# A change to a kernel

A Trainium2 kernel in raw Bass for eight cores. Each change is traced through the code before it is run; then its result is given, and at the end why.

## The reference

~~~python
import functools
import jax, jax.numpy as jnp
from jax import lax
import numpy as np
D_MODEL = 2048
BATCH = 4
SEQ = 2048
DEPTH = 1
DEC_BATCH = 128
DEC_SEQ = 8
PAST_LEN = 16384
PAGE_SIZE = 128
ATTN_WIDTH = D_MODEL // 2
CONV_CH = D_MODEL - ATTN_WIDTH
HEAD_DIM = 64
N_HEADS = ATTN_WIDTH // HEAD_DIM
N_KV_HEADS = max(1, N_HEADS // 4)
GROUP = N_HEADS // N_KV_HEADS
KV_WIDTH = N_KV_HEADS * HEAD_DIM
WINDOW = 128
BLOCK = 128
CONV_K = 3
D_FF = ((8 * D_MODEL // 3 + 255) // 256) * 256
IN_WIDTH = ATTN_WIDTH + 2 * KV_WIDTH + 3 * CONV_CH
SPLITS = [ATTN_WIDTH, ATTN_WIDTH + KV_WIDTH, ATTN_WIDTH + 2 * KV_WIDTH,
          ATTN_WIDTH + 2 * KV_WIDTH + CONV_CH, ATTN_WIDTH + 2 * KV_WIDTH + 2 * CONV_CH]
EPS = 1e-6
NEG = -1e30
kernel_name = "hymba_swa_sink_shortconv_convffn_step"
def _rmsnorm(x, g):
    xf = x.astype(jnp.float32)
    y = xf * lax.rsqrt(jnp.mean(xf * xf, axis=-1, keepdims=True) + EPS) * g.astype(jnp.float32)
    return y.astype(x.dtype)
def _alibi_slopes():
    h = jnp.arange(1, N_HEADS + 1, dtype=jnp.float32)
    return jnp.exp2(-8.0 * h / N_HEADS).reshape(N_KV_HEADS, GROUP)
def _sink_attend(q, k, v, dist, valid, sinks):
    s = jnp.einsum('...qkgd,...skd->...kgqs', q, k,
                   preferred_element_type=jnp.float32) * (HEAD_DIM ** -0.5)
    slopes = _alibi_slopes()[:, :, None, None]
    s = jnp.where(valid, s - slopes * dist, NEG)
    sink = sinks.astype(jnp.float32).reshape(N_KV_HEADS, GROUP)[:, :, None]
    m = jnp.maximum(jnp.max(s, axis=-1), sink)
    p = jnp.exp(s - m[..., None])
    denom = jnp.sum(p, axis=-1) + jnp.exp(sink - m)
    w = (p / denom[..., None]).astype(v.dtype)
    return jnp.einsum('...kgqs,...skd->...qkgd', w, v)
def _attend_prompt(q, k, v, sinks):
    b, t = q.shape[:2]
    nb = t // BLOCK
    qb = q.reshape(b, nb, BLOCK, N_KV_HEADS, GROUP, HEAD_DIM)
    def with_prev(a):
        a = a.reshape(b, nb, BLOCK, N_KV_HEADS, HEAD_DIM)
        prev = jnp.concatenate([jnp.zeros_like(a[:, :1]), a[:, :-1]], axis=1)
        return jnp.concatenate([prev, a], axis=2)
    qi = jnp.arange(BLOCK)[:, None]
    kj = jnp.arange(2 * BLOCK)[None, :]
    dist = qi - kj + BLOCK
    key_pos = jnp.arange(nb)[:, None, None] * BLOCK + kj[None] - BLOCK
    valid = (dist >= 0) & (dist <= WINDOW) & (key_pos >= 0)
    out = _sink_attend(qb, with_prev(k), with_prev(v), dist.astype(jnp.float32),
                       valid[:, None, None], sinks)
    return out.reshape(b, t, ATTN_WIDTH)
def _attend_sample(q, k, v, sinks, k_buf, v_buf):
    b, t = q.shape[:2]
    kk = jnp.concatenate([k_buf.astype(k.dtype), k], axis=1)
    vv = jnp.concatenate([v_buf.astype(v.dtype), v], axis=1)
    qi = jnp.arange(t)[:, None]
    kj = jnp.arange(WINDOW + t)[None, :]
    dist = qi + WINDOW - kj
    valid = (dist >= 0) & (dist <= WINDOW)
    out = _sink_attend(q.reshape(b, t, N_KV_HEADS, GROUP, HEAD_DIM), kk, vv,
                       dist.astype(jnp.float32), valid, sinks)
    return out.reshape(b, t, ATTN_WIDTH)
def _causal_dwconv(u, prev, w):
    t = u.shape[1]
    ext = jnp.concatenate([prev.astype(u.dtype), u], axis=1)
    out = w[0] * ext[:, 0:t]
    for j in range(1, CONV_K):
        out = out + w[j] * ext[:, j:j + t]
    return out, ext[:, t:]
def _layer(x, attend_fn, conv_prev, ffn_prev, g_attn_norm, w_in, attn_sinks, conv_w,
           g_out_attn, g_out_conv, w_out, g_ffn_norm, w_gate, w_up, ffn_conv_w, ffn_conv_b, w_down):
    b, t, _ = x.shape
    h = _rmsnorm(x, g_attn_norm)
    q, k, v, gate_b, gate_c, u_in = jnp.split(h @ w_in, SPLITS, axis=-1)
    k = k.reshape(b, t, N_KV_HEADS, HEAD_DIM)
    v = v.reshape(b, t, N_KV_HEADS, HEAD_DIM)
    attn = attend_fn(q, k, v, attn_sinks)
    conv_out, conv_state = _causal_dwconv(gate_c * u_in, conv_prev, conv_w)
    sconv = gate_b * conv_out
    mixed = jnp.concatenate([_rmsnorm(attn, g_out_attn), _rmsnorm(sconv, g_out_conv)], axis=-1)
    x = x + mixed @ w_out
    h = _rmsnorm(x, g_ffn_norm)
    a, ffn_state = _causal_dwconv(h @ w_gate, ffn_prev, ffn_conv_w)
    x = x + (jax.nn.silu(a + ffn_conv_b) * (h @ w_up)) @ w_down
    return x, k, v, conv_state, ffn_state
def setup_inputs(seed: int = 0) -> dict:
    key = jax.random.key(seed)
    ks = jax.random.split(key, 24)
    f32 = jnp.float32
    nrm = lambda k, shape, s=1.0: (jax.random.normal(k, shape, f32) * s).astype(f32)
    gain = lambda k, shape: 1.0 + 0.02 * jax.random.normal(k, shape, f32)
    return {
        "x_prompt": nrm(ks[0], (BATCH, SEQ, D_MODEL)),
        "x_sample": nrm(ks[1], (DEC_BATCH, DEC_SEQ, D_MODEL)),
        "cache_k_window": nrm(ks[2], (DEPTH, DEC_BATCH, WINDOW, N_KV_HEADS, HEAD_DIM)),
        "cache_v_window": nrm(ks[3], (DEPTH, DEC_BATCH, WINDOW, N_KV_HEADS, HEAD_DIM)),
        "state_conv": nrm(ks[4], (DEPTH, DEC_BATCH, CONV_K - 1, CONV_CH)),
        "state_ffn_conv": nrm(ks[5], (DEPTH, DEC_BATCH, CONV_K - 1, D_FF)),
        "g_attn_norm": gain(ks[6], (DEPTH, D_MODEL)),
        "w_in": nrm(ks[7], (DEPTH, D_MODEL, IN_WIDTH), D_MODEL ** -0.5),
        "attn_sinks": nrm(ks[8], (DEPTH, N_HEADS), 0.5),
        "conv_w": nrm(ks[9], (DEPTH, CONV_K, CONV_CH), CONV_K ** -0.5),
        "g_out_attn": gain(ks[10], (DEPTH, ATTN_WIDTH)),
        "g_out_conv": gain(ks[11], (DEPTH, CONV_CH)),
        "w_out": nrm(ks[12], (DEPTH, D_MODEL, D_MODEL), D_MODEL ** -0.5),
        "g_ffn_norm": gain(ks[13], (DEPTH, D_MODEL)),
        "w_gate": nrm(ks[14], (DEPTH, D_MODEL, D_FF), D_MODEL ** -0.5),
        "w_up": nrm(ks[15], (DEPTH, D_MODEL, D_FF), D_MODEL ** -0.5),
        "ffn_conv_w": nrm(ks[16], (DEPTH, CONV_K, D_FF), CONV_K ** -0.5),
        "ffn_conv_b": nrm(ks[17], (DEPTH, D_FF), 0.01),
        "w_down": nrm(ks[18], (DEPTH, D_FF, D_MODEL), D_FF ** -0.5),
        "g_final": gain(ks[19], (D_MODEL,)),
    }
def reference(x_prompt, x_sample, cache_k_window, cache_v_window, state_conv, state_ffn_conv,
              g_attn_norm, w_in, attn_sinks, conv_w, g_out_attn, g_out_conv, w_out,
              g_ffn_norm, w_gate, w_up, ffn_conv_w, ffn_conv_b, w_down, g_final):
    yp, ys = x_prompt, x_sample
    bp = x_prompt.shape[0]
    kwp, vwp, cvp, ffp = [], [], [], []
    kws, vws, cvs, ffs = [], [], [], []
    for l in range(DEPTH):
        w = (g_attn_norm[l], w_in[l], attn_sinks[l], conv_w[l], g_out_attn[l], g_out_conv[l],
             w_out[l], g_ffn_norm[l], w_gate[l], w_up[l], ffn_conv_w[l], ffn_conv_b[l], w_down[l])
        conv0 = jnp.zeros((bp, CONV_K - 1, CONV_CH), yp.dtype)
        ffn0 = jnp.zeros((bp, CONV_K - 1, D_FF), yp.dtype)
        yp, kp, vp, cp, fp = _layer(yp, _attend_prompt, conv0, ffn0, *w)
        kwp.append(kp[:, -WINDOW:])
        vwp.append(vp[:, -WINDOW:])
        cvp.append(cp)
        ffp.append(fp)
        att_s = functools.partial(_attend_sample, k_buf=cache_k_window[l], v_buf=cache_v_window[l])
        ys, k_s, v_s, c_s, f_s = _layer(ys, att_s, state_conv[l], state_ffn_conv[l], *w)
        kws.append(jnp.concatenate([cache_k_window[l].astype(k_s.dtype), k_s], axis=1)[:, -WINDOW:])
        vws.append(jnp.concatenate([cache_v_window[l].astype(v_s.dtype), v_s], axis=1)[:, -WINDOW:])
        cvs.append(c_s)
        ffs.append(f_s)
    y_prompt = _rmsnorm(yp, g_final)
    y_sample = _rmsnorm(ys, g_final)
    return (y_prompt, y_sample,
            jnp.stack(kwp), jnp.stack(vwp), jnp.stack(cvp), jnp.stack(ffp),
            jnp.stack(kws), jnp.stack(vws), jnp.stack(cvs), jnp.stack(ffs))
~~~

## The kernel

This version passes the check below. Parts that the changes do not touch are left out, as marked.

~~~python
import numpy as np
from contextlib import ExitStack
import concourse.bass as bass
import concourse.mybir as mybir
from concourse.bass_utils import run_bass_kernel_spmd
F32 = mybir.dt.float32
BF16 = mybir.dt.bfloat16
F16 = mybir.dt.float16
ALU = mybir.AluOpType
AF = mybir.ActivationFunctionType
AX = mybir.AxisListType
_ESZ = {F32: 4, BF16: 2, F16: 2}
# ... lines 13 to 16 left out
NC = 1154
# ... lines 18 to 21 left out
    __slots__ = ("eng", "fn", "deps", "dmadeps", "sig", "semval", "dma", "dsem", "dval", "prev_same_sem", "vc")
class Tracker:
# ... lines 24 to 38 left out
    def regions(self, ap):
# ... lines 40 to 47 left out
        ps, pn = pat[0]
# ... lines 49 to 58 left out
        while len(dims) > 1:
            st, cnt = dims[0]
# ... lines 61 to 65 left out
        ext = sum((c - 1) * abs(s) for s, c in dims)
        return [(name, p0, p0 + pn, s * esz, (s + ext + 1) * esz) for s in starts]
    def add(self, eng, fn, reads, writes, dma=None):
        op = _Op()
        op.eng = eng
# ... lines 71 to 86 left out
        for (name, p0, p1, b0, b1) in rregs:
# ... lines 88 to 91 left out
        for (name, p0, p1, b0, b1) in wregs:
# ... lines 93 to 102 left out
        for (name, p0, p1, b0, b1) in rregs:
# ... lines 104 to 149 left out
    def emit(self):
# ... lines 151 to 156 left out
        def wait(eng, sem, val):
            key = (eng, id(sem))
# ... lines 159 to 162 left out
        for op in self.ops:
            eng = op.eng
            need = []
            for e, j in op.deps.items():
                need.append((self.csem[e], self.ops[j].semval))
            for j in op.dmadeps:
                p = self.ops[j]
                need.append((p.dsem, p.dval))
            if op.dma is not None and op.prev_same_sem is not None:
                p = self.ops[op.prev_same_sem]
                need.append((p.dsem, p.dval))
# ... lines 174 to 192 left out
    def dma(self, q, out, in_, after=(), wr=()):
        eo = self.eobj[q]
        return self.add(q, lambda: eo.dma_start(out=out, in_=in_), [in_, *after], [out, *wr], dma=q)
    def mm(self, out, lhsT, rhs, start=True, stop=True, skip=False):
        nc = self.nc
        kw = {"skip_group_check": True} if skip else {}
        return self.add("pe", lambda: nc.tensor.matmul(out, lhsT, rhs, start=start, stop=stop, **kw), [lhsT, rhs], [out])
# ... lines 200 to 202 left out
    def act(self, out, in_, func, bias=None, scale=1.0, accum_out=None):
        nc = self.nc
        kw = {}
        rd = [in_]
        if bias is not None:
            kw["bias"] = bias
            if not isinstance(bias, (int, float)):
                rd.append(bias)
        if not isinstance(scale, (int, float)):
            rd.append(scale)
        kw["scale"] = scale
        wr = [out]
        if accum_out is not None:
            kw["accum_out"] = accum_out
            wr.append(accum_out)
        return self.add("act", lambda: nc.scalar.activation(out=out, in_=in_, func=func, **kw), rd, wr)
    def tt(self, eng, out, in0, in1, op):
        eo = self.eobj[eng]
        return self.add(eng, lambda: eo.tensor_tensor(out=out, in0=in0, in1=in1, op=op), [in0, in1], [out])
    def ts(self, eng, out, in0, s1, s2, op0, op1=None):
# ... lines 223 to 232 left out
    def stt(self, eng, out, in0, scalar, in1, op0, op1):
        eo = self.eobj[eng]
        rd = [in0, in1]
        if not isinstance(scalar, (int, float)):
            rd.append(scalar)
        return self.add(eng, lambda: eo.scalar_tensor_tensor(out=out, in0=in0, scalar=scalar, in1=in1, op0=op0, op1=op1), rd, [out])
    def copy(self, eng, out, in_):
        if eng == "act":
            nc = self.nc
            return self.add("act", lambda: nc.scalar.copy(out=out, in_=in_), [in_], [out])
        eo = self.eobj[eng]
        return self.add(eng, lambda: eo.tensor_copy(out=out, in_=in_), [in_], [out])
# ... lines 245 to 253 left out
V_GA, V_GF, V_GOC, V_CW, V_FW, V_FB, V_GN, V_N = 0, 16, 32, 40, 64, 196, 240, 256
# ... lines 255 to 266 left out
C_GA = C_SH + 16
# ... lines 268 to 271 left out
O_ONE = 1024
# ... lines 273 to 278 left out
O_Z = O_P + 74864
assert O_BC + 2688 <= O_WR and O_C + 9472 <= O_WR
TY = [(0, 258), (258, 514), (514, 770), (770, 1026), (1026, 1282)]
VT = [(0, 2)] + [(2 + 128 * i, 130 + 128 * i) for i in range(9)] + [(1154, 1282)]
# ... lines 283 to 296 left out
DSL = ((("U", 0), ("C", 0)), (("B", 0), ("U", 1)), (("Q", 4), ("Q", 5)), (("C", 1), ("B", 1)), (("Q", 6), ("Q", 7)),
# ... lines 298 to 300 left out
def build_nc(same_engine_sync=True):
    nc = bass.Bass("TRN2", target_bir_lowering=False)
    with ExitStack() as es:
        T = Tracker(nc, es, same_engine_sync=same_engine_sync)
# ... lines 305 to 325 left out
        x2_d = nc.dram_tensor("x2s", [16, 128, NC], F32).ap()
# ... lines 327 to 341 left out
        psall = es.enter_context(nc.psum_tensor("psb", [128, 4096], F32))
        psb = [psall[:, 512 * i:512 * i + 512] for i in range(8)]
        def V(off, shape, dt=F32):
            n = 1
            for s in shape:
                n *= s
            nb = n * _ESZ[dt]
            assert off % 4 == 0 and nb % 4 == 0 and off + nb <= ARENA_BYTES, (off, shape)
            a = arena[:, off // 4:(off + nb) // 4]
            if dt != F32:
                a = a.bitcast(dt)
            if len(shape) == 2:
                a = a.rearrange("p (a b) -> p a b", a=shape[0])
            elif len(shape) == 3:
                a = a.rearrange("p (a b c) -> p a b c", a=shape[0], b=shape[1])
            elif len(shape) == 4:
                a = a.rearrange("p (a b c d) -> p a b c d", a=shape[0], b=shape[1], c=shape[2])
            return a
# ... lines 360 to 367 left out
        onesf = V(O_ONE, [128])
# ... lines 369 to 371 left out
        def col(o):
            return cfv(o, 1)
# ... lines 374 to 405 left out
        mixedT = V(O_Z, [16, NC], F16)
        assert O_H2 == O_Z + 36928
        O_E = O_H2
        accB = V(O_H2 + 8192, [NC])
# ... lines 410 to 414 left out
        aS = V(O_H2 + 52696, [128])
# ... lines 416 to 431 left out
        def wput(i, dst, src, after=()):
# ... lines 433 to 454 left out
        def h_in(t, q):
            a, b = TY[t]
            W = b - a
# ... lines 458 to 469 left out
        def ssum(t, q):
            W = TY[t][1] - TY[t][0]
            T.mm(psb[7][:, 0:W], onesf, sqx[q % 2][:, 0, 0:W], start=(q == 0), stop=(q == 3))
        def rstd1(t):
            W = TY[t][1] - TY[t][0]
# ... lines 475 to 512 left out
        def v_ps(i, bk):
            c0, c1 = VT[i]
            o = 0 if i < 3 else 256 * ((i + 1) % 2)
            return psb[bk[i if i < 3 else 0]][0:c1 - c0, o:o + 256]
        def vq(t, q, bk):
            for i in v_tiles(t):
                c0, c1 = VT[i]
                for k in range(4 * q, 4 * q + 4):
                    T.mm(v_ps(i, bk), hT[:, k, c0:c1], wk(1, k, 0, 256), start=(k == 0), stop=(k == 15), skip=True)
        def v_post(t, bk):
            for i in v_tiles(t):
                c0, c1 = VT[i]
# ... lines 525 to 529 left out
        def v_task(t):
            bk = [rb()]
            for i in v_tiles(t):
                c0, c1 = VT[i]
# ... lines 534 to 536 left out
        def q_mm(qc, t, si, bank, k0=0, k1=16):
# ... lines 538 to 552 left out
        def osum(t, o_):
            W = OW[t]
# ... lines 555 to 557 left out
        def osums(t, n0=0, n1=4):
# ... lines 559 to 639 left out
        T.copy("dve", identh, ident)
        T.tt("dve", ST, ST, cfv(C_SK, 16), ALU.add)
        T.act(ST, ST, AF.Exp)
        T.tt("dve", SH, cfv(C_SH, 16), cfv(C_SK, 16), ALU.add)
        T.act(SH, SH, AF.Exp)
        T.tt("dve", STs.rearrange("p (c t) -> p c t", c=8), STs.rearrange("p (c t) -> p c t", c=8),
             bc_mid(cfv(C_SF, 8), 8), ALU.add)
        T.act(STs, STs, AF.Exp)
        T.dma("sp", goab, goa_d.partition_broadcast(128))
        abank = {"i": 0}
        def ab2():
            b = 4 + 2 * (abank["i"] % 2)
            abank["i"] += 1
            return b
        def load_cache(pr):
            T.dma("pool", KTs, ckt_d[pr].rearrange("p (a b) -> p a b", a=16))
            T.dma("pool", Vc.rearrange("p a b -> p (a b)"), cvt_d[pr])
        def att_S(pr, G, g):
            b0 = ab2()
            for op in range(2):
                for bl in range(2):
                    n = 2 * G + bl + 1
                    q0 = 2 + 128 * (n - 1)
                    k0 = 130 + 128 * (n - 1) - 128 * op
                    for half in range(2):
                        pb = 64 * half
                        T.mm(psb[b0 + half][:, (op * 2 + bl) * 128:(op * 2 + bl + 1) * 128],
                             KT[pb:pb + 64, pr, k0:k0 + 128], mixedT[pb:pb + 64, 4 * pr + g, q0 - 0:q0 + 128])
            def exps():
                for half in range(2):
                    h = 8 * pr + 4 * half + g
                    for op in range(2):
                        T.act(Ef_(half, g)[:, op * 256:op * 256 + 256],
                              psb[b0 + half][:, op * 256:op * 256 + 256], AF.Exp,
                              bias=col((C_BO if op == 0 else C_BP) + h), scale=0.125)
            def masks():
                m = cb[:, B_MF:B_MF + 512] if G == 0 else cb[:, B_M:B_M + 512]
                for half in range(2):
                    T.tt("dve", Ef_(half, g), Ef_(half, g), m, ALU.mult)
            return exps, masks
        def Ef_(half, g):
            return V(O_E + (half * 4 + g) * 1024, [512], BF16)
        ai = {"i": 0}
        def att_PV(pr, G, bl):
            n = 2 * G + bl + 1
            b0 = ab2()
            for g in range(4):
                for half in range(2):
                    j = 2 * pr + half
                    for op in range(2):
                        oo = psb[b0 + half][:, g * 65:g * 65 + 65]
                        lt = Ef_(half, g)[:, (op * 2 + bl) * 128:(op * 2 + bl + 1) * 128]
                        vt = n + 1 - op
                        T.mm(oo, lt, vtm[:, vt, j * 65:(j + 1) * 65], start=(op == 0), stop=(op == 1), skip=True)
            i_ = ai["i"] % 2
            ai["i"] += 1
            c0 = 2 + 128 * (n - 1)
            A_ = mixedT[:, 4 * pr:4 * pr + 4, c0:c0 + 128]
            def fin():
                for half in range(2):
                    dn = den[:, i_ * 8 + half * 4:i_ * 8 + half * 4 + 4]
                    v = psb[b0 + half][:, 0:260].rearrange("p (g d) -> p g d", g=4)
                    T.tt("dve", dn, v[:, :, 64], ST[:, 8 * pr + 4 * half:8 * pr + 4 * half + 4], ALU.add)
                    T.recip(dn, dn)
                    T.tt("dve", A_[:, :, 64 * half:64 * half + 64], v[:, :, 0:64], bc_mid(dn, 64), ALU.mult)
                T.act(junk.rearrange("p (g d) -> p g d", g=4), A_, AF.Square, accum_out=ssqA[:, n, pr:pr + 1])
            return fin
# ... lines 707 to 715 stand in the diff
                c0 = 2 + 128 * (n - 1)
# ... lines 717 to 722 stand in the diff
                T.tr(pt[:, g * m:(g + 1) * m], Abf[pr][0:m, g * 128:(g + 1) * 128], identh[0:m, 0:m])
            T.copy("act", mixedT[:, pr * 4:pr * 4 + 4, c0:c0 + m], pt[:, 0:4 * m].rearrange("p (g t) -> p g t", g=4))
        def halo_S(pr):
            b0 = ab2()
            for half in range(2):
                pb = 64 * half
                T.mm(psb[b0 + half][:, 0:8], KT[pb:pb + 64, pr, 2:130], mixedT[pb:pb + 64, 4 * pr:4 * pr + 4, 0:2])
                T.mm(psb[b0 + half][0:2, 8:16], KT[pb:pb + 64, pr, 0:2], mixedT[pb:pb + 64, 4 * pr:4 * pr + 4, 0:2])
            def soft():
                for half in range(2):
# ... lines 733 to 740 stand in the diff
            for g in range(4):
                for half in range(2):
                    j = 2 * pr + half
                    s = slice(half * 8 + g * 2, half * 8 + g * 2 + 2)
                    oo = psb[b0 + half][0:2, g * 65:g * 65 + 65]
                    T.mm(oo, EhO[:, s], vtm[:, 1, j * 65:(j + 1) * 65], start=True, stop=False, skip=True)
                    T.mm(oo, EhP[0:2, s], vtm[0:2, 0, j * 65:(j + 1) * 65], start=False, stop=True, skip=True)
# ... lines 748 to 750 left out
            def fin():
                for half in range(2):
                    dn = den[0:2, i_ * 8 + half * 4:i_ * 8 + half * 4 + 4]
                    v = psb[b0 + half][0:2, 0:260].rearrange("p (g d) -> p g d", g=4)
                    T.tt("dve", dn, v[:, :, 64], SH[0:2, 8 * pr + 4 * half:8 * pr + 4 * half + 4], ALU.add)
                    T.recip(dn, dn)
                    T.tt("dve", A3[0:2, :, half, :], v[:, :, 0:64], bc_mid(dn, 64), ALU.mult)
                T.act(junk[0:2], Ah[pr][0:2], AF.Square, accum_out=ssqA[0:2, 0, pr:pr + 1])
            return fin
        Ec = [V(O_E + i * 1024, [16, 4, 8], BF16) for i in range(2)]
        En = [V(O_E + 2048 + i * 1024, [16, 4, 8], BF16) for i in range(2)]
        sS = V(O_E + 4096, [512])
        sqS = V(O_E + 6144, [512])
        def samp_S(pr, half):
            b0 = ab2()
            pb = 64 * half
            pc, pn = psb[b0], psb[b0 + 1]
            for s in range(16):
                T.mm(pc[:, s * 32:(s + 1) * 32], KTs[pb:pb + 64, s, :],
                     mixedT[pb:pb + 64, 4 * pr:4 * pr + 4, 1026 + 8 * s:1034 + 8 * s])
            T.mm(pn[:, :], KT[pb:pb + 64, pr, 1154:1282], mixedT[pb:pb + 64, 4 * pr:4 * pr + 4, 1026:1154])
            def soft():
# ... lines 773 to 786 stand in the diff
            X, Y = psb[b0], psb[b0 + 1]
            for half in range(2):
                pb = 64 * half
                j = 2 * pr + half
                en = En[half].rearrange("p a b c -> p (a b c)")
                ec = Ec[half].rearrange("p a b c -> p (a b c)")
                T.mm(X[pb:pb + 64, :], vtm[:, 10, j * 65:j * 65 + 64], en, start=True, stop=False, skip=True)
                for s in range(16):
                    T.mm(X[pb:pb + 64, s * 32:(s + 1) * 32], Vc[:, s, pb:pb + 64], ec[:, s * 32:(s + 1) * 32],
                         start=False, stop=(s == 15), skip=True)
                T.mm(Y[pb:pb + 64, :], onesb, en, start=True, stop=False, skip=True)
                T.mm(Y[pb:pb + 64, :], onesb, ec, start=False, stop=True, skip=True)
            F, R = Af[0], Af[1]
# ... lines 800 to 808 stand in the diff
                          scale=col(C_GA + pr * 4 + g))
                T.act(sqS, F, AF.Square)
                sq4 = sqS.rearrange("p (s g t) -> p s g t", s=16, g=4)
                aV = aS.rearrange("p (s t) -> p s t", s=16)
# ... lines 813 to 816 left out
                    T.tt("pool", aV, aV, sq4[:, :, 1, :], ALU.add)
                T.tt("pool", aV, aV, sq4[:, :, 2, :], ALU.add)
                T.tt("pool", aV, aV, sq4[:, :, 3, :], ALU.add)
            return fin
# ... lines 821 to 828 stand in the diff
        PROD = (("P1", 0, 0), ("P2", 1, 2), ("P6", 0, 5), ("P5", 2, 1), ("P7", 0, 4), ("P3", 2, 3), ("P4", 0, 6))
        def wop(s, name, k):
# ... lines 831 to 838 left out
        def dmm(s, u, p):
            name, bi, q = PROD[p]
            W = OW[u]
            for k in range(8):
                r = OS[u][:, q - 4, k, :] if q > 3 else hT[:, 8 * (q // 2) + k, OA[u][q % 2]:OA[u][q % 2] + W]
                T.mm(psb[bank(s, u, bi)][:, 0:W], wop(s, name, k), r, start=(k == 0 and name in ("P1", "P2", "P5")),
# ... lines 845 to 855 left out
        def ub(c):
            return V(CB[UB[c]], [1188])
        def cbuf(c):
            return V(CB[CBf[c]], [1188])
        def bb(c):
            return V(CB[BB[c]], [1156])
        def x16(ap):
            return ap.rearrange("p (s t) -> p s t", s=16)
        def evict(s, u, p):
            name, bi, q = PROD[p]
            W = OW[u]
            ps = psb[bank(s, u, bi)][:, 0:W]
            sa, sb = [x[:, 0:W] for x in tE[u]]
            def put(ci, h, tmp):
                kind, c = DSL[s][ci]
# ... lines 871 to 874 left out
                elif kind == "C" and a == 994:
                    parts = [(cbuf(c)[:, 868:1028], slice(0, 160), 0), (x16(cbuf(c)[:, 1028:1188])[:, :, 2:10], slice(160, 288), 1)]
                else:
                    buf = {"U": ub, "C": cbuf, "B": bb}[kind](c)
                    parts = [(buf[:, a - 126:a - 126 + W], slice(0, W), 0)]
                for o_, sl, g_ in parts:
                    i0, i1 = ps[:, sl], None if tmp is None else tmp[:, sl]
                    if g_:
                        i0 = x16(i0)
                        i1 = None if i1 is None else x16(i1)
                    if tmp is None:
                        T.copy("act", o_, i0)
                    else:
                        T.tt("dve", o_, i0, i1, ALU.add)
            if name in ("P1", "P5"):
                T.copy("act", sa, ps)
            elif name == "P6":
                T.copy("act", sb, ps)
# ... lines 893 to 895 left out
                put(1, 1, sa)
            elif name == "P3":
# ... lines 898 to 904 stand in the diff
            return x16(buf[:, 1028:1188])
        def conv(c):
            U, C = ub(c), cbuf(c)
            L = 1186
            def mulu():
                T.tt("dve", C[:, 0:1028], C[:, 0:1028], U[:, 0:1028], ALU.mult)
                T.tt("dve", ext(C)[:, :, 2:10], ext(C)[:, :, 2:10], x16(U[:, 1028:1156]), ALU.mult)
                T.copy("act", ext(C)[:, :, 0:2], scT[:, c, :].rearrange("p (s r) -> p s r", s=16))
            def tap0():
                T.act(U[:, 0:L], C[:, 0:L], AF.Copy, scale=col(V_CW + c))
                kept(c)
            def tap(j):
                T.stt("dve", U[:, 0:L], C[:, j:j + L], col(V_CW + 8 * j + c), U[:, 0:L], ALU.mult, ALU.add)
            return [mulu, tap0, lambda: tap(1), lambda: tap(2)]
        def kept(c):
            C = cbuf(c)
            T.copy("pool", cuk[:, c, 0:2], C[:, 1026:1028])
            T.copy("pool", cuk[:, c, 2:34].rearrange("p (s r) -> p s r", s=16), ext(C)[:, :, 8:10])
# ... lines 923 to 954 stand in the diff
        def later(n, f):
            queue.append([clock["n"] + n, f])
        def run_due():
            for it in [x for x in queue if x[0] <= clock["n"]]:
                queue.remove(it)
                it[1]()
# ... lines 961 to 990 stand in the diff
                later(1, samp_PV(st[2]))
# ... lines 992 to 998 stand in the diff
                EV.setdefault((s, q + n), []).append(f)
        where = {kc: s for s in range(NS) for kc in DSL[s]}
        for s in range(NS - 2):
            for q, n in ((8, 0), (9, 1), (10, 2), (12, 3)):
                at(s, q, lambda s=s, n=n: wsum(5 + s, n))
# ... lines 1004 to 1016 stand in the diff
            if s == 0:
                at(s, 0, lambda: load_cache(0))
# ... lines 1019 to 1029 stand in the diff
        last = []
        for s in range(NS - 2):
# ... lines 1032 to 1040 stand in the diff
        assert apos["i"] == len(att)
        def pair(b, W):
            return psall[:, b * 512:b * 512 + 1024].rearrange("p (h c) -> p h c", h=2)[:, :, 0:W]
        def conv7(u):
            U, C = ub(7), cbuf(7)
            c0, c1 = ((0, 578), (578, 1186))[u]
            def mulu():
                if u == 0:
                    T.tt("dve", C[:, 0:580], C[:, 0:580], U[:, 0:580], ALU.mult)
                else:
                    T.tt("dve", C[:, 580:1028], C[:, 580:1028], U[:, 580:1028], ALU.mult)
                    T.tt("dve", ext(C)[:, :, 2:10], ext(C)[:, :, 2:10], x16(U[:, 1028:1156]), ALU.mult)
                    T.copy("act", ext(C)[:, :, 0:2], scT[:, 7, :].rearrange("p (s r) -> p s r", s=16))
            def tap0():
                T.act(U[:, c0:c1], C[:, c0:c1], AF.Copy, scale=col(V_CW + 7))
                if u == 1:
                    kept(7)
# ... lines 1058 to 1076 stand in the diff
            for h in range(2):
                c = c0 + h * W
                T.mm(psb[2 * u + h][:, 0:W], onesf, accB[:, c:c + W], start=True, stop=False)
                T.mm(psb[2 * u + h][:, 0:W], onesf, bb(7)[:, c + 2:c + 2 + W], start=False, stop=True)
            ln = V(O_H2 + 48056, [2, 290])[:, :, 0:W]
            T.act(ln, pair(2 * u, W), AF.Ln, bias=epsc, scale=1.0 / 1024)
# ... lines 1083 to 1090 stand in the diff
        XE = [O_H2 + 5880, O_H2 + 12808, O_P + 63200, O_P + 51328] + [O_H2 + 28432 + i * RWB for i in range(3)]
        XM = [O_P + 12288 + i * RWB for i in range(5)]
# ... lines 1093 to 1118 left out
        def wo_mm(i, h, k0, k1):
            oc, t = ROWS[i]
            a = TA[t][h]
            W = TW[t]
# ... lines 1123 to 1127 left out
        def wo_post(i):
            oc, t = ROWS[i]
            W = TW[t]
# ... lines 1131 to 1135 left out
            else:
                sq = sqw[i % 2][:, :, 0:W]
# ... lines 1138 to 1144 left out
            st = lambda q: T.dma(q, x2_d[oc][:, a:a + 2 * W], x2.rearrange("p h c -> p (h c)"),
# ... lines 1146 to 1154 left out
        def r2_calc(t, b):
            W = TW[t]
# ... lines 1157 to 1163 left out
        def hnorm(eng, t, q, k0=0, k1=8):
            W = TW[t]
            v = hq[t][:, q, k0:k1, 0:W]
            T.tt(eng, v, v, rps[t][:, q % 2].unsqueeze(1).to_broadcast([128, k1 - k0, W]), ALU.mult)
        def hsum(t, o_, a_, b_, eng="dve"):
            W = TW[t]
# ... lines 1170 to 1194 left out
        class BG:
# ... lines 1196 to 1206 left out
            def tick(self, used=0.0):
                self.now += 1
                self.credit = min(self.credit + self.rate - used, 1.0)
                while self.credit > 0:
                    held = set()
                    for n_, it in enumerate(self.q):
                        if it[3] in held:
                            continue
                        if it[0] <= self.now and self.done.get(it[3], -9) + it[4] <= self.now:
                            self.q.pop(n_)
                            self.credit -= it[1]
                            self.done[it[3]] = self.now
                            it[2]()
                            break
                        held.add(it[3])
                    else:
                        return
# ... lines 1224 to 1232 left out
        A_seq = [(s, 0, p) for s in (NS - 2, NS - 1) for p in range(7)]
        B_seq = [(s, 1, p) for s in (NS - 2, NS - 1) for p in range(7)]
        W_seq = [(i, h, 0, 8) for i in range(2) for h in range(2)]
        c6 = conv(6)
        aft = {}
        def on(u, n, *fns):
            aft.setdefault((u, n), []).extend(fns)
        for n, f in enumerate(c6):
            on(0, n, f)
        for n in range(4):
            on(0, 2 + n, lambda n=n: wsum(WINS - 1, n))
        for u in range(2):
            c7 = conv7(u)
            for n, f in enumerate(c7):
                on(u, 6 + n, f)
# ... lines 1248 to 1256 stand in the diff
        on(1, 6, lambda: wload(WINS + 2))
        on(1, 13, lambda: wload(WINS + 3), lambda: wload(WINS + 4))
        seq = []
        for n in range(7):
            seq += [A_seq[2 * n], A_seq[2 * n + 1], B_seq[n]]
        for n in range(7):
# ... lines 1263 to 1269 stand in the diff
                    wo_mm(*it)
# ... lines 1271 to 1282 stand in the diff
            xwload()
        assert not queue
# ... lines 1285 to 1323 left out
        def ext(buf):
            return buf[:, 1026:1186].rearrange("p (s t) -> p s t", s=16)
        PROD = (("P1", 0, 0), ("P2", 1, 2), ("P6", 0, 5), ("P5", 2, 1), ("P7", 0, 4), ("P3", 2, 3), ("P4", 0, 6))
        def wA(A, B, S, inplace):
            def f(name, k):
                if name == "P1":
                    return A[:, B[0] + k, 0:128]
                if name == "P2":
                    return A[:, B[1] + k, 0:128]
                if name == "P4":
                    return A[:, B[1] + k, 128:256]
                if name == "P5":
                    return A[:, B[0] + k, 128:256] if inplace else S[:, 3, k, :]
                return S[:, {"P6": 1, "P7": 0, "P3": 2}[name], k, :]
# ... lines 1338 to 1352 left out
        def gpost(kind, p, t):
            W = TW[t]
# ... lines 1355 to 1639 left out
        T.act(r3[1], r3[1], AF.Exp, scale=-0.5)
# ... lines 1641 to 1658 left out
        for oc in range(16):
            A = dA(24 + oc // 2)
            c0 = (oc % 2) * 128
# ... lines 1662 to 1732 left out
def kernel(x_prompt, x_sample, cache_k_window, cache_v_window, state_conv, state_ffn_conv,
# ... lines 1734 to 1771 left out
    for half in range(2):
# ... lines 1773 to 1785 left out
    for c in range(8):
        b, half = c // 2, c % 2
# ... lines 1788 to 1794 left out
        cv = cv_all[16 * c:16 * (c + 1)]
# ... lines 1796 to 1817 left out
    R = res.results
# ... lines 1819 to 1829 left out
        b, half = c // 2, c % 2
# ... lines 1831 to 1852 left out
~~~

## The check

Each version is built for the chip and then run in the instruction-level simulator with its race detector on. The run must end, and the outputs must be finite and agree with the reference within bounds. A version can fail by a data race, a semaphore race, a deadlock, NaN or inf, wrong values, a read of memory that it has not written, or a refusal by the build. The simulator fills memory that was never written with NaN and refuses most reads of bytes that still belong to an earlier tile.

## Change 1, to the kernel above

~~~diff
--- before.py
+++ after.py
@@ -707,9 +707,13 @@
         def rA_calc(n0, n1, np_=128):
             l_ = lnA[0:np_, n0:n1]
             T.tt("dve", l_, ssqA[0:np_, n0:n1, 0], ssqA[0:np_, n0:n1, 1], ALU.add)
+            later(2, lambda: rA_act(l_, n0, n1, np_))
+        def rA_act(l_, n0, n1, np_):
             T.act(l_, l_, AF.Ln, bias=epsc[0:np_], scale=1.0 / 1024)
             T.act(rAc[0:np_, n0:n1], l_, AF.Exp, scale=-0.5)
         def a_norm(n, pr):
+            assert not pend[pr]
+            mark(pr, 1)
             if n == 0:
                 T.stt("dve", Abf[pr][0:2], Ah[pr][0:2], rAc[0:2, 0:1], goab[0:2, pr * 512:(pr + 1) * 512], ALU.mult, ALU.mult)
             else:
@@ -717,6 +721,7 @@
                 T.stt("dve", Abf[pr].rearrange("p (g d) -> p g d", g=4), mixedT[:, 4 * pr:4 * pr + 4, c0:c0 + 128], rAc[:, n:n + 1],
                       goab[:, pr * 512:(pr + 1) * 512].rearrange("p (g d) -> p g d", g=4), ALU.mult, ALU.mult)
         def trans(n, pr):
+            mark(pr, -1)
             pt = psb[ab2()].bitcast(F16)
             m, c0 = (2, 0) if n == 0 else (128, 2 + 128 * (n - 1))
             for g in range(4):
@@ -733,8 +738,11 @@
                     s = slice(pr * 16 + half * 8, pr * 16 + half * 8 + 8)
                     T.stt("dve", eho[:, half * 8:half * 8 + 8], psb[b0 + half][:, 0:8], 0.125, cfv(C_HO, 32)[:, s], ALU.mult, ALU.add)
                     T.stt("dve", ehp[0:2, half * 8:half * 8 + 8], psb[b0 + half][0:2, 8:16], 0.125, cfv(C_HP, 32)[0:2, s], ALU.mult, ALU.add)
+                later(2, soft2)
+            def soft2():
                 T.act(EhO, eho, AF.Exp)
                 T.act(EhP[0:2], ehp[0:2], AF.Exp)
+                mark("HS", -1)
             return soft
         def halo_PV(pr):
             b0 = ab2()
@@ -773,14 +781,17 @@
                 kv = 2 * pr + half
                 T.stt("dve", sS.rearrange("p (s q) -> p s q", s=16), pc[:, :].rearrange("p (s q) -> p s q", s=16), 0.125,
                       cfv(C_SC + kv * 32, 32).unsqueeze(1).to_broadcast([128, 16, 32]), ALU.mult, ALU.add)
-                T.act(Ec[half].rearrange("p a b c -> p (a b c)"), sS, AF.Exp)
+                later(2, lambda: T.act(Ec[half].rearrange("p a b c -> p (a b c)"), sS, AF.Exp))
                 for g in range(4):
                     h = 8 * pr + 4 * half + g
                     T.act(En[half][:, :, g, :], pn[:, g * 128:(g + 1) * 128].rearrange("p (s t) -> p s t", s=16), AF.Exp,
                           bias=col(C_BN + h), scale=0.125)
+                later(3, soft2)
+            def soft2():
                 m = maskN.rearrange("p (s t) -> p s t", s=16)
                 for g in range(4):
                     T.tt("dve", En[half][:, :, g, :], En[half][:, :, g, :], m, ALU.mult)
+                mark("SS", -1)
             return soft
         def samp_PV(pr):
             b0 = ab2()
@@ -800,9 +811,15 @@
             def fin():
                 T.tt("dve", F.rearrange("p (s q) -> p s q", s=16), Y[:, :].rearrange("p (s q) -> p s q", s=16),
                      STs[:, pr * 32:(pr + 1) * 32].unsqueeze(1).to_broadcast([128, 16, 32]), ALU.add)
+                later(2, fin1)
+            def fin1():
                 T.act(R, F, AF.Ln)
                 T.act(R, R, AF.Exp, scale=-1.0)
+                later(2, fin2)
+            def fin2():
                 T.tt("dve", F, X[:, :], R, ALU.mult)
+                later(2, fin3)
+            def fin3():
                 Fv = F.rearrange("p (s g t) -> p g s t", s=16, g=4)
                 for g in range(4):
                     T.act(mixedT[:, pr * 4 + g, 1026:1154].rearrange("p (s t) -> p s t", s=16), Fv[:, g], AF.Copy,
@@ -821,8 +838,12 @@
         def samp_r():
             ps = psb[ab2()][:, 0:128]
             T.mm(ps, onesf, aS)
+            later(2, lambda: samp_r2(ps))
+        def samp_r2(ps):
             T.act(rS, ps, AF.Ln, bias=epsc, scale=1.0 / 1024)
             T.act(rS, rS, AF.Exp, scale=-0.5)
+            later(2, samp_r3)
+        def samp_r3():
             m = mixedT[:, 0:8, 1026:1154]
             T.tt("dve", m, m, rS.unsqueeze(1).to_broadcast([128, 8, 128]), ALU.mult)
         NS = len(DSL)
@@ -898,7 +919,7 @@
                 put(0, 1, sb)
             elif s == NS - 1:
                 c0, c1 = (2, 290) if u == 0 else (580, 868)
-                T.tt("dve", bb(7)[:, c0:c1], ps[:, W - c1 + c0:W], ub(7)[:, c0 - 2:c1 - 2], ALU.mult)
+                T.tt("dve", mixedT[:, 15, c0 - 2:c1 - 2], ps[:, W - c1 + c0:W], ub(7)[:, c0 - 2:c1 - 2], ALU.mult)
             else:
                 put(1, 0, None)
         def ext(buf):
@@ -923,32 +944,41 @@
         def bmul(c):
             B, A_ = bb(c), ub(c)
             def mul():
-                T.tt("dve", B[:, 2:1028], B[:, 2:1028], A_[:, 0:1026], ALU.mult)
-                T.tt("dve", x16(B[:, 1028:1156]), x16(B[:, 1028:1156]), ext(A_)[:, :, 0:8], ALU.mult)
-            def mix():
-                T.act(mixedT[:, 8 + c, :], B[:, 2:1156], AF.Copy, scale=col(V_GOC + c))
+                bmulx(c, 2, 1156)
             def sq():
-                if c == 0:
-                    T.act(accB, B[:, 2:1156], AF.Square)
-                else:
-                    T.act(B[:, 2:1156], B[:, 2:1156], AF.Square)
-                    T.tt("pool", accB, accB, B[:, 2:1156], ALU.add)
-            return [mul, mix, sq]
+                bsq(c, 2, 1156)
+            return [mul, sq]
+        def bmulx(c, c0, c1):
+            B, A_, m = bb(c), ub(c), mixedT[:, 8 + c]
+            if c0 < 1028:
+                e = min(c1, 1028)
+                T.tt(BM, m[:, c0 - 2:e - 2], B[:, c0:e], A_[:, c0 - 2:e - 2], ALU.mult)
+            if c1 > 1028:
+                T.tt(BM, x16(m[:, 1026:1154]), x16(B[:, 1028:1156]), ext(A_)[:, :, 0:8], ALU.mult)
+        def bsq(c, c0, c1):
+            m = mixedT[:, 8 + c, c0 - 2:c1 - 2]
+            if c == 0:
+                T.act(accB[:, c0 - 2:c1 - 2], m, AF.Square)
+                return
+            T.act(bb(c)[:, c0:c1], m, AF.Square)
+            if c < 7:
+                T.tt("pool", accB[:, c0 - 2:c1 - 2], accB[:, c0 - 2:c1 - 2], bb(c)[:, c0:c1], ALU.add)
+        BM = "dve"
         def att_seq(pr):
             out = []
             for G in range(4):
                 for g in range(4):
-                    out.append((2.6, "S", pr, G, g))
-                out.append((1.5, None))
-                out.append((1.5, "PV", pr, G, 0))
-                out.append((1.5, "PV", pr, G, 1))
+                    out.append((2.1 if pr == 0 else 2.6, "S", pr, G, g))
+                f = 1.2 if pr == 0 else 1.5
+                out += [(f, None), (f, "PV", pr, G, 0), (f, "PV", pr, G, 1)]
                 if pr == 1:
                     out.append((1.0, "R", 2 * G + 1))
-                out.append((1.0, None))
+                out.append((1.0 if pr else 0.8, None))
                 if G == 0 and pr == 1:
-                    out += [(1.0, "HS", 0), (1.0, "HP", 0), (1.0, "HS", 1), (1.0, "HP", 1), (1.0, "HR")]
+                    out += [(1.0, "HS", 0), (4.0, None), (1.0, "HP", 0), (1.0, "HS", 1), (4.0, None), (1.0, "HP", 1), (1.0, "HR")]
                 if G == 2 - pr:
-                    out += [(2.0, "SS", pr, 0), (2.0, "SS", pr, 1), (2.0, None), (3.0, "SP", pr)]
+                    f = 0.8 if pr == 0 else 1.0
+                    out += [(2.5 * f, "SS", pr, 0), (2.5 * f, "SS", pr, 1), (5.0 * f, None), (3.0 * f, "SP", pr), (4.0 * f, None)]
             return out
         queue = []
         clock = {"n": 0}
@@ -961,30 +991,38 @@
         def norms(n):
             later(2, lambda: a_norm(n, 0))
             later(3, lambda: a_norm(n, 1))
-            later(4, lambda: trans(n, 0))
-            later(5, lambda: trans(n, 1))
+            later(6, lambda: trans(n, 0))
+            later(7, lambda: trans(n, 1))
+        pend = {"S": 0, "SS": 0, "HS": 0, 0: 0, 1: 0}
+        def open_(st):
+            return not pend.get({"PV": "S", "SP": "SS", "HP": "HS", "HS": "HS"}.get(st[1]), 0)
+        def mark(key, d):
+            pend[key] += d
         def step(st):
             kind = st[1]
+            if kind in ("S", "SS", "HS"):
+                mark(kind, 1)
             if kind is None:
                 return
             if kind == "S":
                 ex, mk = att_S(*st[2:])
                 ex()
                 later(2, mk)
+                later(2, lambda: mark("S", -1))
             elif kind == "PV":
                 later(1, att_PV(*st[2:]))
             elif kind == "R":
                 n = st[2]
                 later(2, lambda: rA_calc(n, n + 2))
-                later(2, lambda: norms(n))
-                later(5, lambda: norms(n + 1))
+                later(4, lambda: norms(n))
+                later(8, lambda: norms(n + 1))
             elif kind == "HS":
                 later(1, halo_S(st[2]))
             elif kind == "HP":
                 later(1, halo_PV(st[2]))
             elif kind == "HR":
                 later(2, lambda: rA_calc(0, 1, 2))
-                later(2, lambda: norms(0))
+                later(4, lambda: norms(0))
             elif kind == "SS":
                 later(1, samp_S(st[2], st[3]))
             else:
@@ -992,7 +1030,7 @@
                 if st[2] == 0:
                     later(3, lambda: load_cache(1))
                 else:
-                    later(4, samp_r)
+                    later(12, samp_r)
         EV = {}
         def at(s, q, *fns):
             for n, f in enumerate(fns):
@@ -1004,13 +1042,12 @@
         for c in range(6):
             s0 = max(where["U", c], where["C", c]) + 1
             cv = conv(c)
-            at(s0, 0, cv[0], cv[1])
-            at(s0, 3, cv[2])
-            at(s0, 4, cv[3])
+            for q, f in zip((0, 2, 4, 5), cv):
+                at(s0, q, f)
             s1 = where["B", c] + 1
-            if s1 < NS:
-                q = 6 if s1 == s0 else 1
-                at(s1, q, *bmul(c))
+            q = 7 if s1 == s0 else 1
+            for n, f in enumerate(bmul(c)):
+                at(s1, q + 2 * n, f)
         for s in range(NS):
             if s < NS - 2:
                 at(s, 13, lambda s=s: wload(s + 7))
@@ -1019,11 +1056,11 @@
         att = att_seq(0) + att_seq(1)
         apos = {"i": 0, "w": 0.0}
         AW = sum(x[0] for x in att)
-        AQ = 12 * 14 - 8
+        AQ = 12 * 14 - 4
         def tick(frac):
             clock["n"] += 1
             run_due()
-            while apos["i"] < len(att) and apos["w"] < AW * frac:
+            while apos["i"] < len(att) and apos["w"] < AW * frac and open_(att[apos["i"]]):
                 apos["w"] += att[apos["i"]][0]
                 step(att[apos["i"]])
                 apos["i"] += 1
@@ -1032,9 +1069,9 @@
             for q in range(14):
                 p, u = q // 2, q % 2
                 dmm(s, u, p)
-                tick((14 * s + q + 1) / AQ)
                 if last:
                     evict(*last.pop())
+                tick((14 * s + q + 1) / AQ)
                 last.append((s, u, p))
                 for f in EV.get((s, q), ()):
                     f()
@@ -1058,19 +1095,6 @@
             def tap(j):
                 T.stt("dve", U[:, c0:c1], C[:, c0 + j:c1 + j], col(V_CW + 8 * j + 7), U[:, c0:c1], ALU.mult, ALU.add)
             return [mulu, tap0, lambda: tap(1), lambda: tap(2)]
-        def bmulx(c, c0, c1):
-            B, A_ = bb(c), ub(c)
-            if c0 < 1028:
-                e = min(c1, 1028)
-                T.tt("dve", B[:, c0:e], B[:, c0:e], A_[:, c0 - 2:e - 2], ALU.mult)
-            if c1 > 1028:
-                T.tt("dve", x16(B[:, 1028:1156]), x16(B[:, 1028:1156]), ext(A_)[:, :, 0:8], ALU.mult)
-        def bmix(c, c0, c1):
-            B = bb(c)
-            T.act(mixedT[:, 8 + c, c0 - 2:c1 - 2], B[:, c0:c1], AF.Copy, scale=col(V_GOC + c))
-            T.act(B[:, c0:c1], B[:, c0:c1], AF.Square)
-            if c == 6:
-                T.tt("pool", accB[:, c0 - 2:c1 - 2], accB[:, c0 - 2:c1 - 2], B[:, c0:c1], ALU.add)
         def rB(u):
             W = TW[u]
             c0 = TA[u][0]
@@ -1083,8 +1107,9 @@
             T.act(accB[:, c0:c0 + 2 * W].rearrange("p (h c) -> p h c", h=2), ln, AF.Exp, scale=-0.5)
         def mixn(eng, k0, k1, u):
             a, b = ((0, 578), (578, 1154))[u]
-            m = mixedT[:, k0:k1, a:b]
-            T.tt(eng, m, m, accB[:, a:b].unsqueeze(1).to_broadcast([128, k1 - k0, b - a]), ALU.mult)
+            for k in range(k0, k1):
+                m = mixedT[:, k, a:b]
+                T.stt(eng, m, m, col(V_GOC + k - 8), accB[:, a:b], ALU.mult, ALU.mult)
         WOU = [(0, 0), (1, 0), (2, 0), (3, 0), (0, 1), (1, 1), (4, 0), (5, 0), (2, 1), (6, 0), (3, 1), (7, 0),
                (4, 1), (5, 1), (6, 1), (7, 1)]
         ROWS = [(2 * s_ + e_, t_) for s_, t_ in WOU for e_ in range(2)]
@@ -1248,9 +1273,9 @@
             h1 = ((290, 580), (868, 1156))[u]
             fu = ((2, 580), (580, 1156))[u]
             h0 = ((2, 290), (580, 868))[u]
-            on(u, 11, lambda h1=h1: bmulx(7, *h1), lambda h1=h1: bmix(7, *h1))
-            on(u, 12, lambda fu=fu: bmulx(6, *fu), lambda fu=fu: bmix(6, *fu))
-            on(u, 13, lambda h0=h0: bmix(7, *h0))
+            on(u, 11, lambda h1=h1: bmulx(7, *h1), lambda h1=h1: bsq(7, *h1))
+            on(u, 12, lambda fu=fu: bmulx(6, *fu), lambda fu=fu: bsq(6, *fu))
+            on(u, 13, lambda h0=h0: bsq(7, *h0))
         on(0, 13, xwload, lambda: later(1, lambda: rB(0)))
         for k in range(8):
             on(0, 13, lambda k=k: later(2 + k // 2, lambda: mixn("dve", 8 + k, 9 + k, 0)))
@@ -1263,7 +1288,6 @@
             seq.append(B_seq[7 + n])
             if n in (1, 2, 3, 4):
                 seq.append(W_seq[n - 1])
-        queue.clear()
         for it in seq + [None]:
             if it is not None:
                 if len(it) == 4:
@@ -1271,12 +1295,14 @@
                 else:
                     dmm(*it)
             clock["n"] += 1
-            run_due()
+            todo = []
             if last:
                 s, u, p = last.pop()
                 evict(s, u, p)
-                for f in aft.get((u, 7 * (s - NS + 2) + p), ()):
-                    f()
+                todo = aft.get((u, 7 * (s - NS + 2) + p), ())
+            run_due()
+            for f in todo:
+                f()
             if it is not None and len(it) == 3:
                 last.append(it)
         for _ in range(13):
~~~

### Trace

**Step 1. Hunks, in order.**
- `rA_calc`: the Ln/Exp on `lnA` to `rAc` moves two ticks later.
- `a_norm` and `trans`: a `pend[pr]` counter and an assert guard `Abf[pr]`.
- `halo_S`: the exps of `eho`/`ehp` move two ticks later.
- `samp_S`: the exp of `sS` moves +2 and the `En` mask +3.
- `samp_PV`: `fin` becomes `fin`, `fin1`, `fin2`, `fin3`, two ticks apart. It touches `Af[0]`, `Af[1]` and banks X and Y.
- `samp_r`: split in three, with `ps` in an `ab2()` bank.
- Last-slot evict, `bmul`, `bmulx`, `bsq`: the conv product goes straight to `mixedT[:, 8+c]`, and gain `V_GOC` moves into `mixn`.
- `att_seq`: new weights and idle entries.
- `norms`, `step`: trans at +6/+7, norms at +4/+8, `samp_r` at +12, gates by `pend`.
- `at(...)` slots change, `AQ` becomes 164, `tick` moves after `evict`.
- `bmix` is removed, and `mixn` uses `stt` per k.
- Tail: `queue.clear()` is gone and `run_due` follows `evict`.

**Step 2. `rA_calc` and `norms` order.** With R at tick r, `rA_calc` runs at r+2 and `rA_act` at r+4. `norms(n)` runs at r+4 but only queues `a_norm(n,0)` for r+6. So `rAc` is written first. `l_`, `n0` and `n1` are parameters or locals of their own call, so no closure is rebound.

**Step 3. The `Abf` assert.** `trans(n,0)` is at r+10. `norms(n+1)` runs at r+8, which puts `a_norm(n+1,0)` at r+10 too. `run_due` walks the queue in insertion order. `trans(n,0)` was inserted at r+4 and `a_norm(n+1,0)` at r+8, so the mark drops before the assert. HR comes 14 units after R, so `norms(0)` runs at about r+18, after the last trans at r+15. The assert holds.

**Step 4. Pace of the ticks.** For pr 0, each G weighs 8.4+3.6+0.8 = 12.8, four give 51.2, and the sample part adds 2+2+4+2.4+3.2 = 13.6, in all 64.8. For pr 1, each G weighs 10.4+4.5+1+1 = 16.9, four give 67.6, the halo adds 13 and the samples 17, in all 97.6. `AW` = 162.4 over `AQ` = 164 is 0.9902 per tick. `open_` never blocks: S clears at +2 and PV comes 3.3 units later or more, HS clears at +3 and HP is 5 away, the second SS clears at +4 and SP is at least 6 away. No burst builds up.

**Step 5. `sS` reuse.** The first SS at n writes `sS` at n+1 and queues the exp for n+3. For pr 0 the second SS is at n+2 at the earliest, so its soft is also due at n+3 but was inserted later. The exp is issued first, and the tracker orders the overwrite behind it. This closes.

**Step 6. Halo PSUM.** `soft` still reads its banks at +1, and only SBUF is read by `soft2`. `fin` of `halo_PV` is at +1. No third `ab2()` call fits between a write and its read there.

**Step 7. `samp_PV` holds X longer. Can its bank be handed out again?** `b = 4 + 2 * (abank["i"] % 2)` alternates 4 and 6, so the second `ab2()` after SP returns SP's own bank. Before, `fin` read X at +1. Now `fin` is +1 (Y), `fin1` +3, and `fin2` +5 with `T.tt("dve", F, X[:, :], R, ALU.mult)`.

For pr 0, SP weighs 2.4 and the idle entry 3.2. The next S is 5.65 ticks on, and it is the first `ab2()` after SP. No trans is pending because R exists only for pr 1. X is safe there.

**Step 8. The same for pr 1, G = 1.** Here R, idle 1.0, SS 2.5, SS 2.5, idle 5.0 and SP follow one another. Start of R: 64.8 + 16.9 + 13 + 10.4 + 4.5 = 109.6, and 109.6/0.9902 = 110.7, so tick 111. SP starts at 109.6+1+1+2.5+2.5+5 = 121.6, giving 122.8, so tick 123. The next S starts at 128.6, tick 130.

Queue from R at 111 with n = 3:
- `later(4, lambda: norms(n))`: tick 115, trans(3,0) at 121, trans(3,1) at 122.
- `later(8, lambda: norms(n + 1))`: tick 119, trans(4,0) at 125, trans(4,1) at 126.

SP at 123 issues its matmuls at once and takes pair b0. `fin` is at 124, `fin1` at 126, `fin2` at 128.

The trans at 125 runs `pt = psb[ab2()].bitcast(F16)` and gets the other pair. The trans at 126 gets b0 again, which is X = `psb[b0]`. Its four `T.tr` calls fill `pt[:, 0:512]` in F16, 1024 bytes, or fp32 columns 0 to 255 on all 128 partitions. Only then, at 128, does `fin2` read X.

**Step 9. Could anything save X?** `open_` gates only the next att entries, not queued `trans`. `mark(pr, ...)` guards `Abf`, not the banks. The idle (4.0, None) after SP holds back the next S but not trans. The Tracker follows program order, so it makes `fin2` wait for the transposes and faithfully read the new bytes. The Trainium skill's PSUM page says a PE transpose of 2-byte elements never accumulates and overwrites, so the PV sums in those columns are lost.

**Step 10. Kind of failure.** The order is enforced, so this is no race. The overwritten words are pairs of fp16 values read as fp32. Normalised attention of ordinary size has fp16 exponents far below all-ones, so these words are finite, mostly small or moderate. `F = X * R` is wrong for columns 0 to 255, which in the `(s g t)` layout are samples 0 to 7 of 16, heads of pr 1. `fin3` writes them to `mixedT[:, 4:8, 1026:...]`, and `sqS` and `aS` take them too. They reach `w_out` and `y_sample`.

**Step 11. Remaining places.** The last R is at tick 162, so its trans calls reach 177. They land in the tail after tick 168, where `queue.clear()` no longer drops them. W_seq begins later than that. The banks of the tail's `dmm`, set by `bank`, are left out, and so is the layout of `Abf`. In `mixn`, `col(V_GOC + k - 8)` for k = 8..15 replaces the gain of `bmul`'s `mix` and of `bmix`. `bsq` squares before the gain, as `bmix` did. For c = 7, `bsq` leaves the square in `bb(7)`, which `rB` sums. `accB` is first written by c = 0. `BM` is defined before any call runs.

**Step 12. Weighing.** The overwrite of X in step 8 follows from printed constants on every schedule. Its margin is two ticks, not one of rounding. The build should accept every instruction, the waits resolve, and the values stay finite. The forecast is wrong sample outputs.

Verdict before the run: it gives wrong values (chance of passing: 4 in 100).

### Result

The version gave wrong values.

~~~text
output 0 (4, 2048, 2048): relative error 1.523e-03 (under 2e-2 is asked for); farthest at (2, 539, 746): 0.6099278330802917 for 0.6192286014556885
output 1 (128, 8, 2048): relative error 1.590e-01 (under 2e-2 is asked for); farthest at (5, 3, 392): -1.3144396543502808 for 1.081602931022644
output 2 (1, 4, 128, 4, 64): relative error 2.924e-04 (under 2e-2 is asked for); farthest at (0, 0, 11, 3, 18): -2.4276950359344482 for -2.42637300491333
output 3 (1, 4, 128, 4, 64): relative error 3.602e-04 (under 2e-2 is asked for); farthest at (0, 1, 81, 1, 26): 1.311482310295105 for 1.3130754232406616
output 4 (1, 4, 2, 1024): relative error 1.313e-03 (under 2e-2 is asked for); farthest at (0, 3, 1, 876): 3.3865935802459717 for 3.400371789932251
output 5 (1, 4, 2, 5632): relative error 1.636e-03 (under 2e-2 is asked for); farthest at (0, 2, 1, 3424): -0.7492495179176331 for -0.7576764225959778
output 6 (1, 128, 128, 4, 64): relative error 7.340e-05 (under 2e-2 is asked for); farthest at (0, 4, 124, 0, 5): 0.8964393734931946 for 0.8978034257888794
output 7 (1, 128, 128, 4, 64): relative error 9.018e-05 (under 2e-2 is asked for); farthest at (0, 95, 125, 3, 40): -1.1878509521484375 for -1.1860860586166382
output 8 (1, 128, 2, 1024): relative error 1.312e-03 (under 2e-2 is asked for); farthest at (0, 68, 0, 63): 8.96792984008789 for 8.9812650680542
output 9 (1, 128, 2, 5632): relative error 1.526e-01 (under 2e-2 is asked for); farthest at (0, 17, 0, 2552): -0.4369070529937744 for 1.5187716484069824
~~~

## Trying a fix

Step 8 found it: `trans(4,1)` takes X's bank at tick 126, before `fin2` reads X at 128. The message fits: output 1 (1.590e-01) and output 9 (1.526e-01) are the sample results that inherit the wrong attention, while prompt output 0 stays at 1.523e-03.

~~~diff
--- before.py
+++ after.py
@@ -812,4 +812,5 @@
                 T.tt("dve", F.rearrange("p (s q) -> p s q", s=16), Y[:, :].rearrange("p (s q) -> p s q", s=16),
                      STs[:, pr * 32:(pr + 1) * 32].unsqueeze(1).to_broadcast([128, 16, 32]), ALU.add)
+                T.copy("act", sS, X[:, :])
                 later(2, fin1)
             def fin1():
@@ -818,5 +819,5 @@
                 later(2, fin2)
             def fin2():
-                T.tt("dve", F, X[:, :], R, ALU.mult)
+                T.tt("dve", F, sS, R, ALU.mult)
                 later(2, fin3)
             def fin3():
~~~

X and Y are both read one tick after SP, before the second later `ab2()`. `sS` costs no new space: its last exp is issued before SP, and its first overwriter, the next S, comes at least 5.65 ticks after SP, so behind `fin2`. `samp_r` holds its bank two ticks with only one S call between. The left-out places of `Af` and `Abf` remain a small risk, as does any further sample fault now hidden. Chance of passing: 88 in 100.

The patched version passed the check.

The run confirms the cause; the patched version was not run on a chip. The patch cures the overwrite and keeps the staged `fin`, at the price of one ScalarE copy. `ab2()` stays unguarded, so `samp_r` remains safe only by its spacing.

## Why change 1 failed

PSUM words that are still to be read may be overwritten only after their last read has been issued. `ab2()` alternates between 4 and 6 and knows nothing of use, so the schedule alone has to keep that rule. The old code was protected because `fin` read Y and X together at +1. The rule comes from the code's own order plus the PSUM page, by which a 2-byte PE transpose overwrites. The same instruction order would give a chip the same wrong values (not run).

The trace in hindsight. The forecast of the trace was right. Steps 8 and 9 decided it, and their count holds when recounted from `AW` 162.4 over 164. The finite outputs agree with step 10, which had rested on an estimate of the size of the overwritten words. The sound output 0 bears out the closings on the prompt attention and the conv products. Step 11 rested on left-out lines for the tail's `bank` and the layout of `Abf`; output 0 speaks against harm there, and the pass of the patched version, all outputs in bounds, agrees.

To carry over. When a change postpones the last read of a rotating PSUM pair, count every later call of the allocator, queued transposes included, between taking the pair and that read. A dependency tracker that follows program order will not object to a pair handed out too early.
